# A change to a kernel

A Trainium2 kernel in raw Bass. Each change is traced through the code before it is run; then its result is given, and at the end why.

## The inputs

From the reference program:

~~~python
D_MODEL = 1024
BATCH = 1
SEQ = 256
DEPTH = 2
D_MIX = D_MODEL
D_MLSTM = D_MIX // 2
D_S5 = D_MIX - D_MLSTM
MLSTM_HEADS = 4
MLSTM_HEAD_DIM = D_MLSTM // MLSTM_HEADS
MLSTM_CHUNK = 64
CONV_WIDTH = 4
S5_GROUP = 16
S5_GROUPS = D_S5 // S5_GROUP
S5_STATE = 64
D_FF_DENSE = 2816
N_EXPERTS = 8
TOP_K = 2
D_FF_EXPERT = 3584
N_DENSE = (DEPTH + 1) // 2
N_MOE = DEPTH // 2
RMS_EPS = 1e-6
PROJ_SPLITS = (D_MLSTM, 2 * D_MLSTM, 3 * D_MLSTM, 4 * D_MLSTM,
               4 * D_MLSTM + MLSTM_HEADS, 4 * D_MLSTM + 2 * MLSTM_HEADS)
PROJ_COLS = 4 * D_MLSTM + 2 * MLSTM_HEADS + D_S5
kernel_name = "hybrid_mlstm_s5_moe_trunk"
~~~

The reference program's inputs, by name, type and shape:

~~~text
x: float32 [1, 256, 1024]
norm_mix: float32 [2, 1024]
w_in: float32 [2, 1024, 2568]
conv_qk: float32 [2, 4, 1024]
b_igate: float32 [2, 4]
b_fgate: float32 [2, 4]
norm_mlstm: float32 [2, 512]
s5_a_re: float32 [2, 32, 64]
s5_a_im: float32 [2, 32, 64]
s5_log_dt: float32 [2, 32]
s5_b_re: float32 [2, 32, 64, 16]
s5_b_im: float32 [2, 32, 64, 16]
s5_c_re: float32 [2, 32, 16, 64]
s5_c_im: float32 [2, 32, 16, 64]
s5_d: float32 [2, 512]
w_glu: float32 [2, 512, 512]
norm_s5: float32 [2, 512]
w_out: float32 [2, 1024, 1024]
norm_ffn: float32 [2, 1024]
ffn_w_gate: float32 [1, 1024, 2816]
ffn_w_up: float32 [1, 1024, 2816]
ffn_w_down: float32 [1, 2816, 1024]
moe_w_router: float32 [1, 1024, 8]
moe_b_router: float32 [1, 8]
moe_w_gate: float32 [1, 8, 1024, 3584]
moe_w_up: float32 [1, 8, 1024, 3584]
moe_w_down: float32 [1, 8, 3584, 1024]
norm_final: float32 [1024]
~~~

## The kernel

This version passes the check below. Parts that the changes do not touch are left out, as marked.

~~~python
from contextlib import ExitStack
import math
import numpy as np
import concourse.bass as bass
from concourse import mybir
F32 = mybir.dt.float32
F32R = mybir.dt.float32r
I32 = mybir.dt.int32
ALU = mybir.AluOpType
ACT = mybir.ActivationFunctionType
AX = mybir.AxisListType.X
P = 128
SEQ, DM = 256, 1024
NT = SEQ // P
KT = DM // P
DEPTH = 2
DH = 128
NH = 4
DML = NH * DH
DS5 = DM - DML
CW = 4
# ... lines 22 to 27 left out
FD = 2816
FT = FD // P
NE = 8
FE = 3584
GW = 512
NJ = FE // GW
# ... lines 34 to 36 left out
QK = 2 * DML // P
# ... lines 38 to 42 left out
SPLIT = 7
PER_ITEM = 6 * NJ
SPLITS = 2 * PER_ITEM
def item_halves():
    order = []
    for j in range(NJ):
        kinds = [("g", j), ("u", j)] + ([("d", j - 1)] if j else [])
        order += [(k, i, h) for k, i in kinds for h in range(2)]
    return order + [("d", NJ - 1, h) for h in range(2)]
# ... lines 52 to 57 stand in the diff
PI_A = 6.28125
PI_B = float(np.float32(np.round((TWO_PI - PI_A) * 2.0**21) / 2.0**21))
PI_C = TWO_PI - PI_A - PI_B
ROUND_INT = 1.5 * 2.0**23
ROUND_12 = 1.5 * 2.0**11
SIN_SCALE = 6.283185
NEG = -1.0e30
PICK = 3.0e38
GELU_A = 0.044715
GELU_B = math.sqrt(2.0 / math.pi)
VEC_ROWS = [("norm_mix", KT), ("conv", CW * QK), ("norm_mlstm", NH), ("s5_d", CT), ("norm_s5", CT), ("norm_ffn", KT)]
VEC_PER = sum(n for _, n in VEC_ROWS)
def vec_col(l, name, i=0):
    at = l * VEC_PER
    for n, rows in VEC_ROWS:
        if n == name:
            return at + i
        at += rows
# ... lines 76 to 80 left out
def products():
    out = [(("vec",), "V", 0), (("s5p",), "V", 1)]
    turn = {"lo": 0, "hi": 0}
    def lo(name, who):
        out.append((name, who, turn["lo"] % 4))
        turn["lo"] += 1
    def hi(name, who):
        out.append((name, who, 4 + turn["hi"] % 4))
        turn["hi"] += 1
    def norm(l, what):
        for j in range(4):
            lo(("xT", l, what, j), "VA"[j % 2])
    def prep(l):
        for n in ("b_re", "b_im"):
            hi((n, l), "A")
        for n in ("c_re", "c_im"):
            hi((n, l), "V")
    for l in range(DEPTH):
# ... lines 99 to 101 left out
        for i in range(2):
            hi(("u", l, i), "A")
        for i in range(4):
            lo(("bu", l, i), "V")
        y = 0
        for i in range(PAIRS):
            for n in mixer_steps(l).get(i, []):
                out.append((n, "V" if n[0] == "if" else "A", 4 + turn["hi"] % 2))
                turn["hi"] += 1
            if i + 4 < PAIRS:
                lo(("bu", l, i + 4), "V")
# ... lines 113 to 115 left out
        hi(("tr", l), "A")
        for i in range(2):
            lo(("z", l, i), "A")
        for h in range(NH):
            hi(("mu", l, h), "V")
            hi(("sc", l, h), "V")
            if h:
                lo(("num", l, h - 1), "V")
        lo(("num", l, NH - 1), "V")
        hi(("ss", l), "V")
        for t in range(NT):
            for c in range(2):
                hi(("os", l, t, c), "V")
# ... lines 129 to 146 left out
class Banks:
    def __init__(self):
        self.at, self.before = {}, {}
        last, count = {}, {"V": 0, "A": 0}
        n = 0
        for name, who, bank in products():
            count[who] += 1
            n += name[0] != "y"
            self.at[name] = (n, who, count[who], bank)
# ... lines 156 to 158 left out
def chunk_plan():
    plan = []
    for l in range(DEPTH):
        plan += [("u", l), ("q", l), ("k", l), ("v", l), ("o", l), ("glu", l), ("out", l, 0), ("out", l, 1)]
        if l == 0:
            for j in range((FD + GW - 1) // GW):
                plan += [("fg", j), ("fu", j), ("fd", j)]
    return plan
def trunk_kernel(nc, x, norm_mix, w_in, conv_qk, b_igate, b_fgate, norm_mlstm, s5_a_re, s5_a_im, s5_log_dt,
# ... lines 168 to 174 left out
    with ctx:
        def sb(name, shape, dt=F32):
            return ctx.enter_context(nc.sbuf_tensor(name, shape, dt))
        def sem(name):
            return ctx.enter_context(nc.semaphore(name))
        ring = sb("ring", [P, RING, CHUNK])
        arena = sb("arena", [P, 20000])
        arena_end = nc.sbuf_base
        x_res = sb("x_res", [P, NT, DM])
        hn = sb("hn", [P, NT, DM])
        hnT = sb("hnT", [P, KT, SEQ])
        hnT_end = nc.sbuf_base
# ... lines 187 to 199 left out
        w_if = sb("w_if", [P, KT, 2 * NH])
        w_rt = sb("w_rt", [P, KT, NE])
# ... lines 202 to 204 left out
        at = [0]
        def carve(shape, base=None):
            n = int(np.prod(shape))
            a = at[0] if base is None else base
            if base is None:
                at[0] += n
            assert a + n <= 20000, (a, n)
            v = arena[:, a:a + n]
            letters = "abcd"[:len(shape)]
            if len(shape) > 1:
                v = v.rearrange(f"p ({' '.join(letters)}) -> p {' '.join(letters)}",
# ... lines 216 to 221 stand in the diff
        uT = carve([CT, SEQ])
        gT = carve([CT, SEQ])
        ysT = carve([CT, SEQ])
# ... lines 225 to 232 stand in the diff
        back = carve([2, 2, 2, SEQ])
        mix_end = at[0]
        mixT = hn[:, :, :].rearrange("p t d -> p (t d)").rearrange("p (k t) -> p k t", t=SEQ)
        sbase = mix_end - 2 * 2 * 2 * SEQ
        dec = carve([2, SEQ + P], sbase)
        scr = carve([2, SEQ + P], sbase + 2 * (SEQ + P))
        gates = carve([10, SEQ], trig_at)
        pbase = mix_end - 8 * SEQ - 2 * SEQ - 2 * SEQ - 4 * SEQ
        b_raw = sb("b_raw", [P, 2, PAIRS, GP])
        c_raw = sb("c_raw", [P, 2, CT, NS])
        b_blk = carve([2, PAIRS, 2, GP], pbase)
        b_tmp = carve([4, PAIRS, GP], pbase + 4 * PAIRS * GP)
        c_dup = carve([2, CT, 2, NS], pbase + 8 * PAIRS * GP)
        vec_rows = carve([P], 0)
# ... lines 247 to 261 stand in the diff
        xe_hi = nc.alloc_sbuf_tensor_at("xe_hi", [P, KT, P], F32R, offset=hnT_end - 8 * KT * P)
        xe_lo = nc.alloc_sbuf_tensor_at("xe_lo", [P, KT, P], F32R, offset=hnT_end - 4 * KT * P)
        def behind(shape, a):
            n = int(np.prod(shape))
            v = ring_flat[:, MRING * HALF + a:MRING * HALF + a + n]
            return v if len(shape) == 1 else v.rearrange("p (a b) -> p a b", a=shape[0])
        e_silu = behind([2, GW], 0)
        e_hid = behind([3, GW], 1024)
        ye = behind([DM], 3072)
        xe = behind([KT, P], 4096)
        gfin = behind([DM], 5120)
        items = NE + 4
        pick = carve([NT, P], 0)
        pickg = carve([NT, P], 256)
        pickT = carve([NT, P], 512)
        rt = carve([24, NT, NE], 768)
        posI = carve([NT, items], 1152)
        gateI = carve([NT, items], 1176)
        over = carve([8, NE], 1200)
        desc = carve([NE], 1264)
        n_list = sb("n_list", [P, 4], I32)
        ps = [ctx.enter_context(nc.psum_tensor(f"ps{i}", [P, 512], F32)) for i in range(8)]
        s_x = sem("s_x")
        s_par = sem("s_par")
        s_bc = sem("s_bc")
        s_wif = sem("s_wif")
        s_rt_in = sem("s_rt_in")
# ... lines 289 to 295 stand in the diff
        dve_chain = sem("dve_chain")
        act_chain = sem("act_chain")
        pool_chain = sem("pool_chain")
        ms_ready = sem("ms_ready")
        rs_ready = sem("rs_ready")
        hn_ready = sem("hn_ready")
        dt_wide = sem("dt_wide")
# ... lines 303 to 323 left out
        ffn_silu = sem("ffn_silu")
# ... lines 325 to 347 left out
        def bank(name):
            return ps[banks.at[name][3]]
        def arrived(eng, name):
            if name[0] == "y":
                eng.wait_ge(back_used, PAIRS * name[1] + PPC * (name[2] + 1))
            else:
                eng.wait_ge(product_ready, banks.at[name][0])
        def wait_drained(eng, name):
            _, who, n, _ = banks.at[name]
            eng.wait_ge(drained[who], n)
        def open_bank(eng, name):
            if banks.before[name]:
                wait_drained(eng, banks.before[name])
        def chunk(name):
            return ring[:, chunk_no[name] % RING, :]
        def chunk_wait(eng, name):
            n = chunk_no[name]
# ... lines 365 to 377 stand in the diff
            m = place[c]
            eng.wait_ge(half_full[m % MRING], it * (16 * PER_ITEM // MRING) + 16 * (m // MRING + 1))
        def raw_part(q):
            return m_ring[q // 2 % MRING][:, q % 2 * PART:(q % 2 + 1) * PART]
        def part_used(eng, it, kind, j, z=3):
            eng.wait_ge(split_used, it * SPLITS + (part_no(kind, j, z) + 1))
        def v3(ap, k):
            return ap.rearrange("p (k n) -> p k n", k=k)
        block = ctx.enter_context(nc.Block())
        @block.sync
        def _(sp):
# ... lines 389 to 421 left out
            for n, c in enumerate(plan):
# ... lines 423 to 428 left out
                kind = c[0]
                if kind in wcol:
                    a = wcol[kind]
                    dst, src = v3(slot, KT), w_in[c[1], :, a:a + 512]
                elif kind == "glu":
                    dst, src = v3(slot[:, 0:DS5 * CT], CT), w_glu[c[1]]
                elif kind == "out":
                    dst, src = v3(slot, KT), w_out[c[1], :, 512 * c[2]:512 * c[2] + 512]
                else:
                    a, b = c[1] * GW, min(c[1] * GW + GW, FD)
                    if kind == "fd":
                        dst = v3(slot[:, 0:(b - a) // P * DM], (b - a) // P)
                        src = ffn_w_down[0, a:b, :]
                    else:
                        dst = v3(slot[:, 0:KT * (b - a)], KT)
                        src = (ffn_w_gate if kind == "fg" else ffn_w_up)[0, :, a:b]
                sp.dma_start(dst, src.rearrange("(k p) n -> p k n", p=P)).then_inc(ring_full[n % RING], 16)
            def load_item(e, it, first=False):
                for m, (kind, j, h) in enumerate(halves):
# ... lines 448 to 462 left out
                    if first and m == MRING - 1:
                        wait_drained(sp, ("oh", 1, NT - 1, 1))
                        sp.dma_start(gfin, norm_final.rearrange("(a n) -> a n", a=1)
                                     .to_broadcast([P, DM])).then_inc(s_gfin, 16)
# ... lines 467 to 475 left out
            for t in range(NT):
                sp.wait_ge(fin_ready, t + 1)
                sp.dma_start(out[0, t * P:(t + 1) * P, :], hn[:, t, :]).then_inc(s_out, 16)
            sp.wait_ge(s_out, 16 * NT)
        @block.gpsimd
        def _(pool):
            chain = [0]
            def link(ins):
                chain[0] += 1
                ins.then_inc(pool_chain, 1)
                pool.wait_ge(pool_chain, chain[0])
# ... lines 487 to 507 left out
            def phases(l, i2):
# ... lines 509 to 524 left out
                nc.gpsimd.tensor_tensor(phase[:, 0, :, :], turn[:, 0, :, :], turn[:, 1, :, :],
                                        ALU.subtract).then_inc(phase_ready, 1)
# ... lines 527 to 541 left out
        def _(act):
            chain = [0]
            def link(ins):
                chain[0] += 1
                ins.then_inc(act_chain, 1)
                act.wait_ge(act_chain, chain[0])
            def prep(l):
# ... lines 549 to 556 left out
                for i, n in enumerate(("b_re", "b_im")):
                    arrived(act, (n, l))
                    nc.scalar.activation(bT[:, i, :, :], v3(bank((n, l))[:, :], CT),
                                         ACT.Copy).then_inc(drained["A"], 1)
            def xT(l, what):
                for j in (1, 3):
                    arrived(act, ("xT", l, what, j))
                    for k in range(2):
                        c = vec_col(l, ("norm_mix", "norm_ffn")[what], 2 * j + k)
                        ins = nc.scalar.activation(hnT[:, 2 * j + k, :], bank(("xT", l, what, j))[:, k * SEQ:(k + 1) * SEQ],
                                                   ACT.Copy, scale=vec[:, c:c + 1])
                    ins.then_inc(drained["A"], 1)
            def trig_pair(l, i2):
# ... lines 570 to 574 left out
                link(nc.scalar.activation(phase[:, 1, :, :], phase[:, 0, :, :], ACT.Abs))
                nc.scalar.activation(trig[:, b, :, 1, :], phase[:, 0, :, :], ACT.Sin, scale=SIN_SCALE)
                nc.scalar.activation(trig[:, b, :, 0, :], phase[:, 1, :, :], ACT.Sin, scale=-SIN_SCALE,
                                     bias=half_pi[:, 0:1])
                ins = nc.scalar.activation(trig[:, b, :, 2, :], phase[:, 1, :, :], ACT.Sin, scale=-SIN_SCALE,
                                           bias=half_pi[:, 0:1])
                ins.then_inc(trig_ready, 1)
            def mixer(l):
                for i in range(2):
                    arrived(act, ("u", l, i))
                    nc.scalar.activation(uT[:, 2 * i:2 * i + 2, :], v3(bank(("u", l, i))[:, :], 2),
                                         ACT.Copy).then_inc(drained["A"], 1)
                trig_pair(l, 0)
                trig_pair(l, 1)
                for i in range(PAIRS):
                    for n in mixer_steps(l).get(i, []):
                        if n[0] == "if":
                            continue
                        arrived(act, n)
                        src = bank(n)[:, :]
                        if n[0] == "qk":
                            dst = qk_pre[:, 2 * n[2]:2 * n[2] + 2, CW - 1:]
                            nc.scalar.activation(dst, v3(src, 2), ACT.Copy).then_inc(drained["A"], 1)
                        elif n[0] == "v":
                            nc.scalar.activation(v_aug[:, n[2], :, 0:DH], v3(src, NH),
                                                 ACT.Copy).then_inc(drained["A"], 1)
                        else:
                            nc.scalar.activation(o_gate[:, n[2], :], src, ACT.Tanh,
                                                 scale=0.5).then_inc(drained["A"], 1)
                    if i % 2 == 1 and i // 2 + 2 < PAIRS // 2:
                        trig_pair(l, i // 2 + 2)
                    if i in (5, 7, 9, 11):
                        m = (i - 5) // 2
                        act.wait_ge(conv_ready, 4 * l + m + 1)
                        nc.scalar.activation(qk[:, 2 * m:2 * m + 2, :], qk[:, 2 * m:2 * m + 2, :],
                                             ACT.Silu).then_inc(qk_ready, 1)
# ... lines 611 to 620 left out
                arrived(act, ("tr", l))
                nc.scalar.activation(small[:, 32:32 + 4 * NH], bank(("tr", l))[:, 0:4 * NH],
                                     ACT.Copy).then_inc(drained["A"], 1)
                for i in range(2):
                    arrived(act, ("z", l, i))
                    nc.scalar.activation(ysT[:, 2 * i:2 * i + 2, :], v3(bank(("z", l, i))[:, :], 2), ACT.Tanh,
                                         scale=0.25).then_inc(drained["A"], 1)
                for h in range(NH):
                    wait_drained(act, ("mu", l, h))
                    nc.scalar.activation(dec[:, h % 2, :], dec[:, h % 2, :], ACT.Exp).then_inc(dec_ready, 1)
                for i in range(2):
                    arrived(act, ("hmT", l, i))
                    for k in range(2):
                        c = vec_col(l, "norm_mlstm", 2 * i + k)
# ... lines 635 to 654 stand in the diff
                part_used(act, it, "g", j)
                if type(it) is not int or it * NJ + j > 1:
                    act.wait_ge(v_hid, it * NJ + (j - 1 + (j == 0)))
                nc.scalar.activation(e_silu[:, j % 2, :], ps[2 * (j % 2)][:, :], ACT.Silu).then_inc(a_silu, 1)
            def hidden_out(it, j):
                act.wait_ge(e_tr, it * NJ + (j + 1))
                nc.scalar.activation(hidT_hi[:, :, :], v3(ps[4][:, :], 4), ACT.Copy).then_inc(a_hT, 1)
            def y_out(it):
                part_used(act, it, "d", NJ - 1)
                nc.scalar.activation(ye[:, 0:512], ps[6][:, :], ACT.Copy)
                nc.scalar.activation(ye[:, 512:1024], ps[7][:, :], ACT.Copy).then_inc(a_ye, 1)
            def split(it, q, first):
                if q % 2 == 0:
                    half_wait(act, it, halves[q // 2])
                if q >= SPLIT or not first:
                    act.wait_ge(split_used, it * SPLITS + (q - SPLIT + 1))
                nc.scalar.activation(w_hi[:, q % SPLIT, :], raw_part(q), ACT.Copy).then_inc(hi_ready, 1)
            def item(it, first=False):
                for q in range(SPLITS):
# ... lines 674 to 683 left out
                    if q == after_part(part_no("u", 1, 3)):
                        act.wait_ge(e_pt, it + 1)
                        nc.scalar.activation(pickT, v3(ps[5][:, 0:SEQ], NT), ACT.Copy).then_inc(a_pt, 1)
                    split(it, q, first)
            wait_drained(act, ("oh", 1, NT - 1, 1))
# ... lines 689 to 700 left out
        def _(dve):
            V = nc.vector
            chain = [0]
            def link(ins):
                chain[0] += 1
                ins.then_inc(dve_chain, 1)
                dve.wait_ge(dve_chain, chain[0])
            def norm(n):
                for t in range(NT):
                    ins = V.tensor_tensor_reduce(out=hn[:, t, :], in0=x_res[:, t, :], in1=x_res[:, t, :], scale=1.0,
                                                 scalar=0.0, op0=ALU.mult, op1=ALU.add, accum_out=small[:, t:t + 1])
                link(ins)
                V.tensor_scalar(small[:, 0:NT], small[:, 0:NT], 1.0 / DM, EPS, ALU.mult, ALU.add).then_inc(ms_ready, 1)
                dve.wait_ge(rs_ready, n)
                for t in range(NT):
                    if n == 4 * DEPTH + 1:
                        continue
                    V.tensor_scalar(hn[:, t, :], x_res[:, t, :], small[:, t:t + 1], None,
                                    ALU.mult).then_inc(hn_ready, 1)
            def xT(l, what):
                for j in (0, 2):
                    arrived(dve, ("xT", l, what, j))
                    for k in range(2):
                        c = vec_col(l, ("norm_mix", "norm_ffn")[what], 2 * j + k)
                        ins = V.tensor_scalar(hnT[:, 2 * j + k, :], bank(("xT", l, what, j))[:, k * SEQ:(k + 1) * SEQ],
                                              vec[:, c:c + 1], None, ALU.mult)
                    ins.then_inc(drained["V"], 1)
            def prep(l):
# ... lines 729 to 780 left out
                for i, n in enumerate(("c_re", "c_im")):
# ... lines 782 to 789 left out
                    ins.then_inc(drained["V"], 1)
            def s5_tile(l, i):
# ... lines 792 to 798 left out
                ins.then_inc(drained["V"], 1)
# ... lines 800 to 810 left out
            def y_tile(l, c):
                arrived(dve, ("y", l, c))
                col = vec_col(l, "s5_d", c)
                V.scalar_tensor_tensor(out=ysT[:, c, :], in0=uT[:, c, :], scalar=vec[:, col:col + 1],
                                       in1=bank(("y", l, c))[:, 0:SEQ], op0=ALU.mult,
                                       op1=ALU.add).then_inc(drained["V"], 1)
            def conv(l, m):
                wait_drained(dve, ("qk", l, m))
                for w in range(CW):
                    for k in (2 * m, 2 * m + 1):
                        col = vec_col(l, "conv", w * QK + k)
                        src = qk_pre[:, k, w:w + SEQ]
# ... lines 823 to 827 left out
                    if w < CW - 1:
                        link(ins)
                ins.then_inc(conv_ready, 1)
            def gate_sums(l):
# ... lines 832 to 836 left out
                link(V.scalar_tensor_tensor(out=G(4), in0=G(0), scalar=0.0, in1=G(3), op0=ALU.min,
                                            op1=ALU.subtract))
                link(V.tensor_tensor_scan(G(5), ones[0:NH, 0:1].to_broadcast([NH, SEQ]), G(4), 0.0,
                                          ALU.mult, ALU.add))
                link(V.scalar_tensor_tensor(out=G(6), in0=G(9), scalar=b_if[:, l, 0:1], in1=G(5), op0=ALU.add,
                                            op1=ALU.subtract))
                link(V.tensor_tensor_scan(G(2), G(6), G(6), 0.0, ALU.max, ALU.max))
                V.scalar_tensor_tensor(out=G(7), in0=G(5), scalar=-1.0, in1=G(2), op0=ALU.mult,
                                       op1=ALU.subtract).then_inc(g_in, 1)
            def head(l, h):
                arrived(dve, ("mu", l, h))
                mu = bank(("mu", l, h))
                if h >= 2:
                    arrived(dve, ("num", l, h - 2))
# ... lines 851 to 855 left out
                V.scalar_tensor_tensor(out=dec[:, h % 2, SEQ:], in0=mu[:, P:SEQ], scalar=a1, in1=cmask[:, 0:P],
                                       op0=ALU.add, op1=ALU.min).then_inc(drained["V"], 1)
                arrived(dve, ("sc", l, h))
                dve.wait_ge(dec_ready, NH * l + h + 1)
                V.scalar_tensor_tensor(out=scr[:, h % 2, :], in0=bank(("sc", l, h))[:, 0:SEQ + P], scalar=DH ** -0.5,
                                       in1=dec[:, h % 2, :], op0=ALU.mult, op1=ALU.mult).then_inc(drained["V"], 1)
            def head_out(l, h):
                arrived(dve, ("num", l, h))
                num = v3(bank(("num", l, h))[:, :], 2)
                e = small[:, 32 + 2 * NH:32 + 4 * NH].rearrange("p (t h) -> p t h", t=NT)[:, :, h:h + 1]
                d = small[:, 48 + 2 * h:50 + 2 * h].unsqueeze(2)
                link(V.scalar_tensor_tensor(out=d, in0=num[:, :, DH:DH + 1], scalar=-1.0, in1=e, op0=ALU.mult,
                                            op1=ALU.max))
                link(V.scalar_tensor_tensor(out=d, in0=num[:, :, DH:DH + 1], scalar=1.0, in1=d, op0=ALU.mult,
                                            op1=ALU.max))
                link(V.reciprocal(d, d))
                for t in range(NT):
                    ins = V.tensor_scalar(hm[:, t, h, :], num[:, t, 0:DH], small[:, 48 + 2 * h + t:49 + 2 * h + t],
                                          None, ALU.mult)
                ins.then_inc(drained["V"], 1)
                wait_drained(dve, ("num", l, h))
                for t in range(NT):
                    ins = V.tensor_tensor_reduce(out=rot[:, 0, 0, t * P:(t + 1) * P], in0=hm[:, t, h, :],
# ... lines 879 to 884 stand in the diff
            arrived(dve, ("vec",))
            V.tensor_copy(vec[:, :], bank(("vec",))[:, 0:DEPTH * VEC_PER]).then_inc(drained["V"], 1)
            arrived(dve, ("s5p",))
# ... lines 888 to 895 stand in the diff
            for l in range(DEPTH):
                norm(4 * l + 1)
                xT(l, 0)
                for i in range(PAIRS):
                    s5_tile(l, i)
                    if i % PPC == PPC - 1 and i // PPC:
                        y_tile(l, i // PPC - 1)
                    if i == 3:
                        arrived(dve, ("if", l))
                        gb = bank(("if", l))
                        V.tensor_copy(hm[0:NH, 0, :, :].rearrange("p a b -> p (a b)"),
                                      gb[0:NH, :]).then_inc(drained["V"], 1)
# ... lines 908 to 919 left out
                kept = v3(hm[0:NH, 0, :, :].rearrange("p a b -> p (a b)"), 2)
# ... lines 921 to 946 left out
                arrived(dve, ("ss", l))
                V.tensor_scalar(small[:, 8:8 + NT], bank(("ss", l))[:, 0:NT], 1.0 / DS5, 16.0 * EPS, ALU.mult,
                                ALU.add).then_inc(drained["V"], 1)
                V.tensor_scalar(small[:, 16:16 + NT * NH], small[:, 16:16 + NT * NH], 1.0 / DH, EPS, ALU.mult,
                                ALU.add).then_inc(ms_ready, 1)
                dve.wait_ge(rs_ready, 4 * l + 3)
                for t in range(NT):
                    for h in range(NH):
                        c = 16 + t * NH + h
                        ins = V.scalar_tensor_tensor(out=hm[:, t, h, :], in0=hm[:, t, h, :], scalar=small[:, c:c + 1],
                                                     in1=o_gate[:, t, h * DH:(h + 1) * DH], op0=ALU.mult, op1=ALU.mult)
                ins.then_inc(hm_ready, 1)
                for t in range(NT):
                    for c in range(2):
                        arrived(dve, ("os", l, t, c))
                        xs = x_res[:, t, 512 * c:512 * c + 512]
                        V.scalar_tensor_tensor(out=xs, in0=bank(("os", l, t, c))[:, :], scalar=small[:, 8 + t:9 + t],
                                               in1=xs, op0=ALU.mult, op1=ALU.add).then_inc(drained["V"], 1)
                for t in range(NT):
                    for c in range(2):
                        arrived(dve, ("oh", l, t, c))
                        xs = x_res[:, t, 512 * c:512 * c + 512]
                        wait_drained(dve, ("os", l, t, c))
                        V.tensor_tensor(xs, bank(("oh", l, t, c))[:, :], xs, ALU.add).then_inc(drained["V"], 1)
                wait_drained(dve, ("oh", l, NT - 1, 1))
# ... lines 972 to 991 stand in the diff
            row = lambda ap: ap.unsqueeze(1).to_broadcast([P, NT, NE])
            for e in range(NE):
                ins = V.memset(desc[:, e:e + 1], float(NE - e))
            link(ins)
            dve.wait_ge(s_rt_in, 32)
            arrived(dve, ("router",))
            V.tensor_tensor(R(0), bank(("router",))[:, 0:NT * NE].rearrange("p (t e) -> p t e", t=NT), row(b_rt[:, :]),
                            ALU.add).then_inc(drained["V"], 1)
# ... lines 1000 to 1010 left out
            V.tensor_tensor(R1(7), R1(4), R1(1), ALU.subtract).then_inc(route_in, 1)
# ... lines 1012 to 1019 left out
            arrived(dve, ("pos",))
# ... lines 1021 to 1023 left out
            V.tensor_scalar(R(13), R(13), 1.0, None, ALU.subtract)
# ... lines 1025 to 1033 left out
            for k in range(3):
# ... lines 1035 to 1041 left out
                link(V.tensor_scalar(posI[:, :, NE + k:NE + k + 1], R1(15), float(P), None, ALU.subtract))
# ... lines 1043 to 1056 left out
            def take_tokens(it):
                for half, b in ((0, 5), (1, 2)):
                    dve.wait_ge(e_gather, it * 2 + (half + 1))
                    k = slice(4 * half, 4 * half + 4)
                    w = vec[:, gcol + 4 * half:gcol + 4 * half + 4].unsqueeze(2).to_broadcast([P, 4, P])
                    V.tensor_tensor(xe[:, k, :], v3(ps[b][:, :], 4), w, ALU.mult).then_inc(xe_steps, 1)
# ... lines 1063 to 1065 left out
                    V.tensor_tensor(xe_lo[:, k, :], xe[:, k, :], xe_hi[:, k, :].bitcast(F32),
                                    ALU.subtract).then_inc(v_xe, 1)
# ... lines 1068 to 1079 left out
            def hidden_low(it, j):
                dve.wait_ge(a_hT, it * NJ + (j + 1))
                V.tensor_tensor(hidT_lo[:, :, :], v3(ps[4][:, :], 4), hidT_hi[:, :, :].bitcast(F32),
                                ALU.subtract).then_inc(v_hT, 1)
            def item(it, first=False):
                for q in range(SPLITS):
# ... lines 1086 to 1100 left out
                    V.tensor_tensor(w_lo[:, q % SPLIT, :], raw_part(q), w_hi[:, q % SPLIT, :].bitcast(F32),
                                    ALU.subtract).then_inc(lo_ready, 1)
# ... lines 1103 to 1119 left out
        def _(pe):
            M = nc.tensor.matmul
# ... lines 1122 to 1150 left out
            def have_hnT(l, what):
                for j in range(4):
                    wait_drained(pe, ("xT", l, what, j))
# ... lines 1154 to 1160 left out
            def mixer(l):
                have_hnT(l, 0)
                chunk_wait(pe, ("u", l))
# ... lines 1164 to 1178 left out
                for i in range(PAIRS):
                    for n in mixer_steps(l).get(i, []):
# ... lines 1181 to 1188 left out
                        elif n[0] == "qk":
                            c = ("q" if n[2] < 2 else "k", l)
                            chunk_wait(pe, c)
                            a = (n[2] % 2) * 2 * P
                            done(channels(n, v3(chunk(c), KT), (a, a + P)))
                        else:
                            chunk_wait(pe, (n[0], l))
# ... lines 1196 to 1206 left out
                    if i == 0:
                        wait_drained(pe, ("c_im", l))
# ... lines 1209 to 1222 left out
                chunk_wait(pe, ("glu", l))
                pe.wait_ge(glu_ready, CT * (l + 1))
                w = v3(chunk(("glu", l))[:, 0:DS5 * CT], CT)
                for i in range(2):
                    n = ("z", l, i)
                    open_bank(pe, n)
                    for m in range(2):
                        a = (2 * i + m) * P
                        for k in range(CT):
                            ins = M(bank(n)[:, m * SEQ:(m + 1) * SEQ], w[:, k, a:a + P], gT[:, k, :],
                                    start=(k == 0), stop=(k == CT - 1))
                    done(ins)
                def numerator(h):
                    n = ("num", l, h)
                    open_bank(pe, n)
                    wait_drained(pe, ("sc", l, h))
                    num = v3(bank(n)[:, :], 2)
                    s = scr[:, h % 2, :]
                    M(num[:, 0, 0:DH + 1], s[:, 0:P], v_aug[:, 0, h, :], start=True, stop=True)
                    M(num[:, 1, 0:DH + 1], s[:, P:SEQ], v_aug[:, 0, h, :], start=True, stop=False)
                    done(M(num[:, 1, 0:DH + 1], s[:, SEQ:], v_aug[:, 1, h, :], start=False, stop=True))
                pe.wait_ge(qk_ready, 4 * (l + 1))
                for h in range(NH):
                    n = ("mu", l, h)
                    open_bank(pe, n)
                    done(M(bank(n)[:, 0:SEQ], head_pick[:, h, :], gates[0:NH, 2, :], start=True, stop=True))
                    n = ("sc", l, h)
                    open_bank(pe, n)
                    M(bank(n)[:, 0:SEQ], qk[:, NH + h, 0:P], qk[:, h, :], start=True, stop=True)
                    done(M(bank(n)[:, SEQ:SEQ + P], qk[:, NH + h, P:SEQ], qk[:, h, P:SEQ], start=True, stop=True))
# ... lines 1253 to 1257 left out
                open_bank(pe, n)
                for t in range(NT):
                    for c in range(CT):
                        ins = M(bank(n)[:, t:t + 1], gT[:, c, t * P:(t + 1) * P], ones[:, 0:1],
                                start=(c == 0), stop=(c == CT - 1))
                done(ins)
                for part, k0 in (("os", CT), ("oh", 0)):
                    if part == "oh":
                        pe.wait_ge(hm_ready, l + 1)
                        for i in range(2):
                            n = ("hmT", l, i)
                            open_bank(pe, n)
# ... lines 1270 to 1276 left out
                    for t in range(NT):
                        for c in range(2):
                            n = (part, l, t, c)
                            chunk_wait(pe, ("out", l, c))
                            open_bank(pe, n)
                            for k in range(4):
                                ins = M(bank(n)[:, :], mixT[:, k0 + k, t * P:(t + 1) * P],
                                        v3(chunk(("out", l, c)), KT)[:, k0 + k, :], start=(k == 0), stop=(k == 3))
# ... lines 1285 to 1287 left out
            done(nc.tensor.transpose(bank(("vec",))[:, 0:DEPTH * VEC_PER], vec_rows[0:DEPTH * VEC_PER, :],
                                     ident[0:DEPTH * VEC_PER, 0:DEPTH * VEC_PER]))
            pe.wait_ge(dt_wide, 1)
            done(nc.tensor.transpose(bank(("s5p",))[:, 0:96], s5_rows[0:96, :], ident[0:96, 0:96]))
            prep(0)
            for l in range(DEPTH):
                norm(l, 0)
                mixer(l)
# ... lines 1296 to 1330 stand in the diff
                    down(FT - 1)
            pe.wait_ge(s_rt_in, 32)
            open_bank(pe, ("router",))
            for t in range(NT):
                for k in range(KT):
                    ins = M(bank(("router",))[:, t * NE:(t + 1) * NE], hnT[:, k, t * P:(t + 1) * P], w_rt[:, k, :],
                            start=(k == 0), stop=(k == KT - 1))
            done(ins)
            pe.wait_ge(route_mask, 1)
            open_bank(pe, ("pos",))
            b = bank(("pos",))
            M(b[:, 0:NE], lower[:, :], rt[:, 6, 0, :], start=True, stop=True)
            M(b[:, NE:2 * NE], ones[:, :], rt[:, 6, 0, :], start=True, stop=False)
            M(b[:, NE:2 * NE], lower[:, :], rt[:, 6, 1, :], start=False, stop=True)
            M(b[:, 2 * NE:3 * NE], ones[:, :], rt[:, 6, 0, :], start=True, stop=False)
            done(M(b[:, 2 * NE:3 * NE], ones[:, :], rt[:, 6, 1, :], start=False, stop=True))
            def gather(it):
                pe.wait_ge(v_pick, it + 1)
                for half, b in ((0, 5), (1, 2)):
                    for k in range(4):
                        a = (4 * half + k) * P
                        for t in range(NT):
                            ins = M(ps[b][:, k * P:(k + 1) * P], hn[:, t, a:a + P], pick[:, t, :],
                                    start=(t == 0), stop=(t == NT - 1))
                    ins.then_inc(e_gather, 1)
            def swiglu(it, kind, j, b):
                for z in range(4):
                    q = part_no(kind, j, z)
                    pe.wait_ge(lo_ready, it * SPLITS + (q + 1))
                    hi, lo = v3(w_hi[:, q % SPLIT, :], 2), v3(w_lo[:, q % SPLIT, :], 2)
                    if j == 0 and kind == "g" and z % 2 == 0:
                        pe.wait_ge(v_xe, it * 2 + (z // 2 + 1))
                    for i in range(2):
                        k = 2 * z + i
                        M(ps[b][:, :], xe_hi[:, k, :], hi[:, i, :], start=(k == 0), stop=False)
                        M(ps[b][:, :], xe_lo[:, k, :], hi[:, i, :], start=False, stop=False)
                        ins = M(ps[b][:, :], xe_hi[:, k, :], lo[:, i, :], start=False, stop=(k == KT - 1))
                    ins.then_inc(split_used, 1)
            def transpose_hidden(it, j):
                pe.wait_ge(v_hid, it * NJ + (j + 1))
                for i in range(GW // P):
# ... lines 1372 to 1374 left out
            def down(it, j):
                pe.wait_ge(v_hT, it * NJ + (j + 1))
                for z in range(4):
                    q = part_no("d", j, z)
                    pe.wait_ge(lo_ready, it * SPLITS + (q + 1))
                    for n in range(2):
                        y = ps[6 + n][:, :]
                        cols = slice(512 * n, 512 * n + 512)
                        M(y, hidT_hi[:, z, :], w_hi[:, q % SPLIT, cols], start=(j == 0 and z == 0), stop=False)
                        M(y, hidT_lo[:, z, :], w_hi[:, q % SPLIT, cols], start=False, stop=False)
                        ins = M(y, hidT_hi[:, z, :], w_lo[:, q % SPLIT, cols], start=False,
                                stop=(j == NJ - 1 and z == 3))
                    ins.then_inc(split_used, 1)
            def scatter(it):
                pe.wait_ge(a_ye, it)
                pe.wait_ge(a_pt, it)
                for t in range(NT):
                    for c in range(2):
                        M(ps[SCATTER[2 * t + c]][:, :], pickT[:, t, :], ye[:, 512 * c:512 * c + 512], start=True,
# ... lines 1394 to 1451 left out
~~~

## The check

Each version is built for the chip and then run in the instruction-level simulator with its race detector on. The run must end, and the outputs must be finite and agree with the reference within bounds. A version can fail by a data race, a semaphore race, a deadlock, NaN or inf, wrong values, a read of memory that it has not written, or a refusal by the build. The simulator fills memory that was never written with NaN and refuses most reads of bytes that still belong to an earlier tile.

## Change 1, to the kernel above

~~~diff
--- before.py
+++ after.py
@@ -52,6 +52,11 @@
 SCATTER = (0, 1, 6, 7)
 def part_no(kind, j, z=0):
     return 2 * item_halves().index((kind, j, z // 2)) + z % 2
+def ffn_parts():
+    order = []
+    for f in range(FT):
+        order += [("fg", f), ("fu", f)] + ([("fd", f - 1)] if f else [])
+    return order + [("fd", FT - 1)]
 def after_part(n):
     return n + 1 + SPLIT
 TWO_PI = 2.0 * math.pi
@@ -216,6 +221,9 @@
                                 **{k: s for k, s in zip(letters[1:], shape[1:])})
             return v
         qk_pre = carve([QK, SEQ + CW - 1])
+        turn = carve([3, 2, SEQ])
+        phase = carve([2, 2, SEQ])
+        shared = at[0]
         qk = carve([QK, SEQ])
         v_aug = carve([NT, NH, DH + 1])
         o_gate = carve([NT, DML])
@@ -225,8 +233,6 @@
         hm = carve([NT, NH, DH])
         trig_at = at[0]
         trig = carve([2, 2, 3, SEQ])
-        turn = carve([3, 2, SEQ])
-        phase = carve([2, 2, SEQ])
         rot = carve([2, 2, SEQ])
         drive = carve([2, SEQ])
         state = carve([2, SEQ])
@@ -247,15 +253,19 @@
         s5_rows = carve([P], P)
         dt_rows = carve([2], 2 * P)
         assert pbase + 8 * PAIRS * GP + 4 * CT * NS <= mix_end
-        fbase = QK * (SEQ + CW - 1)
-        f_silu = carve([2, SEQ], fbase)
-        f_hid = carve([3, SEQ], fbase + 2 * SEQ)
-        sq = hn[:, :, :]
         ring_flat = ring[:, :, :].rearrange("p s n -> p (s n)")
         m_ring = [ring_flat[:, s * HALF:(s + 1) * HALF] for s in range(MRING)]
         split_bytes = 4 * SPLIT * PART
         w_hi = nc.alloc_sbuf_tensor_at("w_hi", [P, SPLIT, PART], F32R, offset=arena_end - 2 * split_bytes)
         w_lo = nc.alloc_sbuf_tensor_at("w_lo", [P, SPLIT, PART], F32R, offset=arena_end - split_bytes)
+        assert KT * SEQ <= QK * (SEQ + CW - 1) and 4 * (20000 - shared) >= 2 * split_bytes
+        hnT_hi = nc.alloc_sbuf_tensor_at("hnT_hi", [P, KT, SEQ], F32R, offset=arena_end - 4 * 20000)
+        hnT_lo = nc.alloc_sbuf_tensor_at("hnT_lo", [P, KT, SEQ], F32R, offset=hnT_end - 4 * KT * SEQ)
+        hn_at = hnT_end - 4 * KT * SEQ - 4 * NT * DM
+        f_hid_hi = nc.alloc_sbuf_tensor_at("f_hid_hi", [P, 3, SEQ], F32R, offset=hn_at)
+        f_hid_lo = nc.alloc_sbuf_tensor_at("f_hid_lo", [P, 3, SEQ], F32R, offset=hn_at + 4 * 3 * SEQ)
+        f_silu = hn[:, 1, DM - 3 * SEQ:DM - SEQ].rearrange("p (a b) -> p a b", a=2)
+        f_hid = hn[:, 1, DM - SEQ:DM]
         hidT_at = arena_end - 2 * split_bytes - 8 * GW
         hidT_hi = nc.alloc_sbuf_tensor_at("hidT_hi", [P, GW // P, P], F32R, offset=hidT_at)
         hidT_lo = nc.alloc_sbuf_tensor_at("hidT_lo", [P, GW // P, P], F32R, offset=hidT_at + 4 * GW)
@@ -289,7 +299,12 @@
         s_gfin = sem("s_gfin")
         ring_full = [sem(f"ring_full{i}") for i in range(RING)]
         half_full = [sem(f"half_full{i}") for i in range(MRING)]
-        ffn_down = sem("ffn_down")
+        ffn_x_hi = sem("ffn_x_hi")
+        ffn_x_lo = sem("ffn_x_lo")
+        ffn_hi = sem("ffn_hi")
+        ffn_lo = sem("ffn_lo")
+        ffn_used = sem("ffn_used")
+        ffn_hid = sem("ffn_hid")
         product_ready = sem("product_ready")
         drained = {"V": sem("drained_v"), "A": sem("drained_a")}
         consts = sem("consts")
@@ -365,13 +380,24 @@
             eng.wait_ge(ring_full[n % RING], 16 * (n // RING + 1))
         def wait_unused(eng, c):
             kind, i = c[0], c[1]
-            if kind == "fd" and i < FD // GW:
-                eng.wait_ge(ffn_down, i + 1)
+            if kind in ("fg", "fu", "fd"):
+                f = min((i + 1) * GW // P, FT) - 1
+                eng.wait_ge(ffn_lo, f_parts.index((kind, f)) + 1)
                 return
             last = {"u": ("u", i, 1), "q": ("qk", i, 1), "k": ("qk", i, 3), "v": ("v", i, 1), "o": ("o", i, 1),
-                    "glu": ("z", i, 1), "out": ("oh", i, NT - 1, c[-1]), "fd": ("ffn", NT - 1, 1),
-                    "fg": ("gu", min(4 * i + 3, FT - 1)), "fu": ("gu", min(4 * i + 3, FT - 1))}[kind]
+                    "glu": ("z", i, 1), "out": ("oh", i, NT - 1, c[-1])}[kind]
             arrived(eng, last)
+        f_parts = ffn_parts()
+        def ffn_raw(n):
+            kind, f = f_parts[n]
+            j, i = divmod(f, GW // P)
+            width = min(GW, FD - j * GW)
+            if kind == "fd":
+                return chunk((kind, j))[:, i * DM:(i + 1) * DM]
+            return v3(chunk((kind, j))[:, 0:KT * width], KT)[:, :, i * P:(i + 1) * P]
+        def ffn_split(n, w):
+            part = w[:, n % SPLIT, :]
+            return part if f_parts[n][0] == "fd" else v3(part, KT)
         halves = item_halves()
         place = {c: m for m, c in enumerate(halves)}
         def half_wait(eng, it, c):
@@ -635,20 +661,42 @@
                         ins = nc.scalar.activation(mixT[:, 2 * i + k, :], bank(("hmT", l, i))[:, k * SEQ:(k + 1) * SEQ],
                                                    ACT.Copy, scale=vec[:, c:c + 1])
                     ins.then_inc(drained["A"], 1)
+            def ffn_high(n):
+                kind, f = f_parts[n]
+                chunk_wait(act, (kind, f * P // GW))
+                if n >= SPLIT:
+                    if f_parts[n - SPLIT][0] == "fu":
+                        arrived(act, ("gu", f_parts[n - SPLIT][1]))
+                    else:
+                        act.wait_ge(ffn_used, sum(c[0] != "fu" for c in f_parts[:n - SPLIT + 1]))
+                nc.scalar.activation(ffn_split(n, w_hi), ffn_raw(n), ACT.Copy).then_inc(ffn_hi, 1)
             prep(0)
             for l in range(DEPTH):
                 xT(l, 0)
                 mixer(l)
                 if l == 0:
                     prep(1)
+                if l == 0:
+                    wait_drained(act, ("oh", 0, NT - 1, 1))
+                    wait_drained(act, ("c_im", 1))
+                    for n in range(SPLIT):
+                        ffn_high(n)
                 xT(l, 1)
                 if l == 0:
-                    for f in range(FT):
-                        arrived(act, ("gu", f))
-                        if f >= 2:
-                            wait_drained(act, ("gu", f - 2))
-                        nc.scalar.activation(f_silu[:, f % 2, :], bank(("gu", f))[:, 0:SEQ],
-                                             ACT.Silu).then_inc(ffn_silu, 1)
+                    for j in range(4):
+                        wait_drained(act, ("xT", 0, 1, j))
+                        k = slice(2 * j, 2 * j + 2)
+                        nc.scalar.activation(hnT_hi[:, k, :], hnT[:, k, :], ACT.Copy).then_inc(ffn_x_hi, 1)
+                    for n in range(SPLIT, len(f_parts) + SPLIT):
+                        kind, f = f_parts[n - SPLIT]
+                        if kind == "fu":
+                            arrived(act, ("gu", f))
+                            if f >= 2:
+                                wait_drained(act, ("gu", f - 2))
+                            nc.scalar.activation(f_silu[:, f % 2, :], bank(("gu", f))[:, 0:SEQ],
+                                                 ACT.Silu).then_inc(ffn_silu, 1)
+                        if n < len(f_parts):
+                            ffn_high(n)
             act.wait_ge(route_in, 1)
             nc.scalar.activation(rt[:, 8, :, 0:1], rt[:, 7, :, 0:1], ACT.Exp).then_inc(route_exp, 1)
             def silu(it, j):
@@ -879,6 +927,25 @@
                                                  in1=hm[:, t, h, :], scale=1.0, scalar=0.0, op0=ALU.mult,
                                                  op1=ALU.add, accum_out=small[:, 16 + t * NH + h:17 + t * NH + h])
                 return ins
+            def mixer_pads():
+                V.memset(qk_pre[:, :, 0:CW - 1], 0.0)
+                link(V.memset(v_aug[:, :, :, DH:DH + 1], 1.0))
+            def ffn_low(n):
+                dve.wait_ge(ffn_hi, n + 1)
+                V.tensor_tensor(ffn_split(n, w_lo), ffn_raw(n), ffn_split(n, w_hi).bitcast(F32),
+                                ALU.subtract).then_inc(ffn_lo, 1)
+            def ffn_hidden(f):
+                dve.wait_ge(ffn_silu, f + 1)
+                if f >= 3:
+                    arrived(dve, ("gu", f - 1))
+                if f:
+                    dve.wait_ge(ffn_hid, f)
+                V.tensor_tensor(f_hid, f_silu[:, f % 2, :], bank(("gu", f))[:, SEQ:2 * SEQ],
+                                ALU.mult).then_inc(drained["V"], 1)
+                wait_drained(dve, ("gu", f))
+                link(V.tensor_copy(f_hid_hi[:, f % 3, :], f_hid))
+                V.tensor_tensor(f_hid_lo[:, f % 3, :], f_hid, f_hid_hi[:, f % 3, :].bitcast(F32),
+                                ALU.subtract).then_inc(ffn_hid, 1)
             dve.wait_ge(s_par, 16 * (2 * len(VEC_ROWS) + 5))
             V.tensor_copy(s5_rows[64:96, :].rearrange("p (h s) -> p h s", h=2),
                           dt_rows[64:96, :].unsqueeze(2).to_broadcast([32, 2, NS])).then_inc(dt_wide, 1)
@@ -888,8 +955,7 @@
             V.tensor_copy(s5p[:, :, :, :].rearrange("p a l g -> p (a l g)"),
                           bank(("s5p",))[:, 0:3 * DEPTH * PAIRS]).then_inc(drained["V"], 1)
             wait_drained(dve, ("s5p",))
-            V.memset(qk_pre[:, :, 0:CW - 1], 0.0)
-            link(V.memset(v_aug[:, :, :, DH:DH + 1], 1.0))
+            mixer_pads()
             dve.wait_ge(consts, 1)
             prep(0)
             dve.wait_ge(s_x, 16)
@@ -972,20 +1038,29 @@
                 if l == 0:
                     prep(1)
                 norm(4 * l + 4)
+                if l == 0:
+                    ffn_low(0)
+                    ffn_low(1)
                 xT(l, 1)
                 if l == 0:
-                    for f in range(FT):
-                        dve.wait_ge(ffn_silu, f + 1)
-                        if f >= 3:
-                            arrived(dve, ("gu", f - 1))
-                        V.tensor_tensor(f_hid[:, f % 3, :], f_silu[:, f % 2, :], bank(("gu", f))[:, SEQ:2 * SEQ],
-                                        ALU.mult).then_inc(drained["V"], 1)
+                    for j in range(4):
+                        wait_drained(dve, ("xT", 0, 1, j))
+                        dve.wait_ge(ffn_x_hi, j + 1)
+                        k = slice(2 * j, 2 * j + 2)
+                        V.tensor_tensor(hnT_lo[:, k, :], hnT[:, k, :], hnT_hi[:, k, :].bitcast(F32),
+                                        ALU.subtract).then_inc(ffn_x_lo, 1)
+                    for n in range(2, len(f_parts) + SPLIT + 1):
+                        if n > SPLIT and f_parts[n - SPLIT - 1][0] == "fu":
+                            ffn_hidden(f_parts[n - SPLIT - 1][1])
+                        if n < len(f_parts):
+                            ffn_low(n)
                     for t in range(NT):
                         for c in range(2):
                             arrived(dve, ("ffn", t, c))
                             xs = x_res[:, t, 512 * c:512 * c + 512]
                             V.tensor_tensor(xs, bank(("ffn", t, c))[:, :], xs, ALU.add).then_inc(drained["V"], 1)
                     wait_drained(dve, ("ffn", NT - 1, 1))
+                    mixer_pads()
             R = lambda i: rt[:, i, :, :]
             R1 = lambda i: rt[:, i, :, 0:1]
             wide = lambda i: rt[:, i, :, 0:1].to_broadcast([P, NT, NE])
@@ -1296,35 +1371,44 @@
                 if l == 0:
                     prep(1)
                 norm(l, 1)
-                have_hnT(l, 1)
+                if l == 1:
+                    have_hnT(l, 1)
                 if l == 0:
                     def down(f):
-                        j, i = divmod(f, GW // P)
-                        chunk_wait(pe, ("fd", j))
-                        n = min(GW, FD - j * GW) // P
-                        w = v3(chunk(("fd", j))[:, 0:n * DM], n)
-                        wait_drained(pe, ("gu", f))
+                        n = f_parts.index(("fd", f))
+                        pe.wait_ge(ffn_hid, f + 1)
+                        pe.wait_ge(ffn_lo, n + 1)
+                        hi, lo = ffn_split(n, w_hi), ffn_split(n, w_lo)
                         for t in range(NT):
+                            h_hi = f_hid_hi[:, f % 3, t * P:(t + 1) * P]
+                            h_lo = f_hid_lo[:, f % 3, t * P:(t + 1) * P]
                             for c in range(2):
                                 if f == 0:
                                     open_bank(pe, ("ffn", t, c))
-                                ins = M(bank(("ffn", t, c))[:, :], f_hid[:, f % 3, t * P:(t + 1) * P],
-                                        w[:, i, 512 * c:512 * c + 512], start=(f == 0), stop=(f == FT - 1))
+                                y = bank(("ffn", t, c))[:, :]
+                                cols = slice(512 * c, 512 * c + 512)
+                                M(y, h_hi, hi[:, cols], start=(f == 0), stop=False)
+                                M(y, h_lo, hi[:, cols], start=False, stop=False)
+                                ins = M(y, h_hi, lo[:, cols], start=False, stop=(f == FT - 1))
                                 if f == FT - 1:
                                     done(ins)
-                        if i == n - 1 and f < FT - 1:
-                            ins.then_inc(ffn_down, 1)
+                        if f < FT - 1:
+                            ins.then_inc(ffn_used, 1)
                     for f in range(FT):
-                        j, i = divmod(f, GW // P)
-                        width = min(GW, FD - j * GW)
-                        n = ("gu", f)
-                        open_bank(pe, n)
+                        open_bank(pe, ("gu", f))
                         for m, c in enumerate(("fg", "fu")):
-                            chunk_wait(pe, (c, j))
-                            w = v3(chunk((c, j))[:, 0:KT * width], KT)
+                            n = f_parts.index((c, f))
+                            pe.wait_ge(ffn_lo, n + 1)
+                            hi, lo = ffn_split(n, w_hi), ffn_split(n, w_lo)
+                            y = bank(("gu", f))[:, m * SEQ:(m + 1) * SEQ]
                             for k in range(KT):
-                                ins = M(bank(n)[:, m * SEQ:(m + 1) * SEQ], w[:, k, i * P:(i + 1) * P], hnT[:, k, :],
-                                        start=(k == 0), stop=(k == KT - 1))
+                                if f == 0 and m == 0 and k % 2 == 0:
+                                    pe.wait_ge(ffn_x_lo, k // 2 + 1)
+                                M(y, hi[:, k, :], hnT_hi[:, k, :], start=(k == 0), stop=False)
+                                M(y, hi[:, k, :], hnT_lo[:, k, :], start=False, stop=False)
+                                ins = M(y, lo[:, k, :], hnT_hi[:, k, :], start=False, stop=(k == KT - 1))
+                            if m == 0:
+                                ins.then_inc(ffn_used, 1)
                         done(ins)
                         if f:
                             down(f - 1)
~~~

### Trace

1. The diff, in order.
- `ffn_parts()` gives an order of FFN weight parts.
- `turn` and `phase` move up behind `qk_pre`; `shared` marks their end.
- The old `f_silu`/`f_hid` in the arena go. `hnT_hi` takes the arena's start, `hnT_lo` lies on `hnT`, and `f_hid_hi`, `f_hid_lo`, `f_silu` and `f_hid` lie inside `hn`.
- `ffn_down` is replaced by `ffn_x_hi`, `ffn_x_lo`, `ffn_hi`, `ffn_lo`, `ffn_used`, `ffn_hid`.
- `wait_unused` for FFN chunks now waits on `ffn_lo`; `ffn_raw` and `ffn_split` are views.
- ScalarE: `ffn_high`, the `hnT_hi` copies, silu inside the part loop.
- VectorE: `mixer_pads`, `ffn_low`, `ffn_hidden`, the `hnT_lo` subtractions.
- TensorE: three matmuls per product in place of one.

2. Arena words. `qk_pre` 8*259 = 2072, `turn` to 3608, `phase` to 4632 = `shared`. `qk` to 6680, `v_aug` to 7712, `o_gate` to 8736, `uT`/`gT`/`ysT` to 11808, `hm` to 12832, `trig` to 15904, `rot` 16928, `drive` 17440, `state` 17952, `back` 20000. The total is exactly the 20000 allowed, as before. `gates` needs 2560 words and `trig` gives 3072. With 1024-word parts, `w_hi` is 5664..12832 and `w_lo` 12832..20000. The assert asks 4*(20000-4632) = 61472 >= 57344, and 2048 <= 2072. Both hold.

3. Does `w_hi` or `w_lo` land on live mixer data? Before `ffn_high(0)`, ScalarE waits for `("oh", 0, NT - 1, 1)` and `("c_im", 1)` drained. The first follows every matmul using `hm`, `gT` and `v_aug`; the second follows prep's transposes from words 15904 on. `ffn_low(0)` waits on `ffn_hi`, so it inherits both. `turn` and `phase` at 2072..4632 touch neither `hnT_hi` (0..2048) nor `w_hi`. The destroyed pads are rewritten by the second `mixer_pads()`, after the last `ffn` arrives. Closed.

4. Is `hnT_lo` on top of `hnT` safe? Each subtraction reads and writes the same elements, after `ffn_x_hi` says ScalarE has read pair j. TensorE waits `ffn_x_lo` at k = 0, 2, 4, 6. Layer 1 still calls `have_hnT`. Closed.

5. Part indices: `fg f` = 3f-1, `fu f` = 3f, `fd f` = 3f+4 in the middle; `fg0` is 0, `fu0` is 1. Silu(f) runs on ScalarE at n = 3f+7, `ffn_hidden(f)` on VectorE at n = 3f+8. Can the pipeline lock? `ffn_high(3f+8)` reuses the slot of `fd(f-1)`, whose matmuls need `ffn_hid` f, produced at n = 3f+5, already possible. For f = 0, `ffn_high(8)` needs `gu0`, which needs parts 0 and 1 only. Increments of `ffn_used` come as fg0, fg1, fd0, fg2, fd1, matching the count without `fu`. The tail needs no unseen part. No cycle appears. Chunk release waits on `ffn_lo`, and VectorE reads the raw bytes last, so it is sound too.

6. `hn` layout, in words from its start. `hn` has 2*1024 = 2048 words and `hn_at` is its start. `f_hid_hi` is 0..768, `f_hid_lo` 768..1536. `f_silu = hn[:, 1, DM - 3 * SEQ:DM - SEQ]` is `hn[:, 1, 256:768]`, words 1280..1792. `f_hid` is 1792..2048. The four need 768+768+512+256 = 2304 words in 2048. Thus `f_hid_lo` slot 2 and `f_silu` slot 0 are the same words 1280..1536. Is that sharing ordered?

7. f = 2. VectorE reads silu slot 0, writes `f_hid` and then `f_hid_lo` slot 2. Silu(3) uses slot 1. Silu(4) writes slot 0 after `arrived(("gu", 4))`. TensorE order is gu3, down2, gu4, and the Trainium skill's TensorE page states that matmuls start and complete in program order, so down2 has read slot 2. This trip is ordered.

8. f = 5. `ffn_hidden(5)` writes `f_hid_lo[:, 2, :]`, words 1280..1536. Silu(6) writes `f_silu[:, 0, :]`, the same words. Waits before silu(6): `arrived(("gu", 6))`, `wait_drained(("gu", 4))`, and through `ffn_high(22..24)` gu5 arrived and `ffn_used` for fd4 and fg6. gu6 needs `ffn_lo` for parts 17 and 18 (value 19), which VectorE issues before `ffn_hidden(5)` at n = 23. TensorE's down4 needs `ffn_hid` 5, that is hidden(4). Nothing in this chain waits for `ffn_hid` 6.
On the other side, `ffn_hidden(5)` waits `ffn_silu` 6 (silu(5)), gu4 and `ffn_hid` 5; none waits for silu(6). The two writes are unordered.

9. The reader is exposed as well. TensorE issues gu6, then down5, which reads `f_hid_lo` slot 2. Silu(6) starts once gu6 arrives, with no wait on down5. Silu(6)'s write and down5's read therefore have no order either. Whichever write lands first, the other can destroy it: down5 can take silu values as its low part, or the f = 6 hidden values can come from a remainder. The same pattern returns at f = 11 and f = 17, where f is odd and f % 3 = 2.

10. Other reuse in that hunk. `f_hid_hi` slot f%3 waits for gu(f-1), which follows down(f-3). `f_hid` is guarded by `ffn_hid` f. The first silu follows gu0, after the transposes that read `hn`. Silu reads the bank before VectorE does, through `ffn_silu`. All these are ordered.

11. Forecast. Step 8 and step 9 give SBUF accesses by ScalarE, VectorE and TensorE to the same words with no order on any schedule, inside layer 0's FFN. The race detector should meet this before outputs are compared; wrong values are the consequence ranked second. The build should accept the overlapping allocations, since the kernel already overlays tensors at fixed offsets.

Verdict before the run: it fails with a data race (chance of passing: 4 in 100).

### Result

The version read memory that it had not written, or went out of bounds.

~~~text
RuntimeError: Attempt to read data for sbuf tensor f_hid_lo_54 (id: 36) accessed memory that's potentially conflicting with
  - hn (line 182, 
~~~

## Trying a fix

Steps 6, 8 and 9 found it. The message, cut after `hn (line 182, `, refuses a read of `f_hid_lo`; `f_silu` is a view of `hn` sharing words 1280..1536 with its slot 2. The new `f_silu` line is the fault and needs separate words.

~~~diff
--- before.py
+++ after.py
@@ -265,5 +265,5 @@
         f_hid_hi = nc.alloc_sbuf_tensor_at("f_hid_hi", [P, 3, SEQ], F32R, offset=hn_at)
         f_hid_lo = nc.alloc_sbuf_tensor_at("f_hid_lo", [P, 3, SEQ], F32R, offset=hn_at + 4 * 3 * SEQ)
-        f_silu = hn[:, 1, DM - 3 * SEQ:DM - SEQ].rearrange("p (a b) -> p a b", a=2)
+        f_silu = carve([2, SEQ], shared)
         f_hid = hn[:, 1, DM - SEQ:DM]
         hidT_at = arena_end - 2 * split_bytes - 8 * GW
~~~

`f_silu` takes arena words 4632..5144, after `phase` and below `w_hi` at 5664. Only `qk` lay there, and its layer 0 readers precede `gu0`, for which the first silu waits. The next conv follows the last hidden product on VectorE. `f_hid_lo` ends at 1536 of `hn` and `f_hid` starts at 1792. The space fits and no wait changes. The remaining risk is a second fault in the split pipeline or in left-out lines, which the first one hid. Chance of passing: 84 in 100.

The patched version passed the check.

The run confirms that separate words for `f_silu` pass the whole check; the patched version was not run on a chip. The patch cures the fault, adds no wait and gives up nothing. The forecast's "Only `qk` lay there" is false: `hidT_hi` takes words 4640 to 5152, but it is written only in the later expert phase. The assert could also count the new 512 words: 4*(20000-5144) = 59424 >= 57344 holds.

## Why change 1 failed

The deciding rule is in the check: most reads of bytes that still belong to an earlier tile are refused. Before the change, `f_silu` and `f_hid` lay side by side in the arena from `fbase` on, over words of `qk` that the FFN of layer 0 does not use, so the silu values shared no words with the hidden values that TensorE reads.

At f = 2 the clash is harmless, as step 7 shows. The instruction that met the refusal is likely `down(5)`.

By the code a chip would be harmed (not run): `down(5)` could multiply by silu values in place of low parts, or silu(6) could be overwritten by a low part.

The trace in hindsight. Steps 6 to 9 reached the overlap, and the recount agrees, with first exposure at f = 5.

Step 11 went wrong: "The race detector should meet this before outputs are compared". It ranked the detector only against wrong values and never against the simulator's ownership test. The check states that the simulator "refuses most reads of bytes that still belong to an earlier tile". The two views have different names, `hn` and `f_hid_lo`. Step 9 already had silu(6) free to write before `down(5)` reads, so the ownership refusal was open on the printed code. Which check speaks first depends on simulated timing and the checker's order, so the refusal of a read deserved at least equal weight, and the verdict "it fails with a data race" named the wrong kind of failure.

Step 11 also took the deliberate overlays as harmless to the build, which the run bears out, but did not ask under which name the last write to those bytes came.

To carry over. When buffers with separate names are laid over one tensor at hand-computed offsets, add up their words against its size. Where two overlap, see that each write through one name is ordered after the last read through the other and before the next write through it. Also find which name wrote the bytes last before each read, since the simulator may refuse the read before a race is reported.
